# SSD scan: intra-chunk decay exponent built on the Vector engine from a stored negated cumulative sum

A Trainium2 kernel in Tile, reviewed for correctness before it was run.

## The reference

~~~python
import math
import jax, jax.numpy as jnp
from jax import lax
import numpy as np
D_MODEL = 1024
BATCH = 1
SEQ = 2048
DEPTH = 1
N_META = 16
D_SSD = D_MODEL
SSD_HEAD_DIM = 64
SSD_HEADS = D_SSD // SSD_HEAD_DIM
SSD_GROUPS = 4
SSD_STATE = 128
SSD_CONV_K = 4
SSD_CHUNK = 128
SSD_CONV_DIM = D_SSD + 2 * SSD_GROUPS * SSD_STATE
GLA_HEADS = 4
GLA_DK = D_MODEL // 2
GLA_DV = D_MODEL
GLA_HEAD_K = GLA_DK // GLA_HEADS
GLA_HEAD_V = GLA_DV // GLA_HEADS
GLA_GATE_RANK = 16
GLA_GATE_TEMP = 16.0
GLA_CHUNK = 64
N_BRANCH = 2
D_BRANCH = D_MODEL
IN_WIDTHS = (
    D_SSD,
    SSD_CONV_DIM,
    SSD_HEADS,
    GLA_DK,
    GLA_DK,
    GLA_DV,
    GLA_DV,
    GLA_GATE_RANK,
    N_BRANCH * D_MODEL,
)
N_IN = sum(IN_WIDTHS)
EPS = 1e-6
kernel_name = "hybrid_ssd_gla_gated_merge"
def rmsnorm(x, w):
    xf = x.astype(jnp.float32)
    y = xf * lax.rsqrt(jnp.mean(xf * xf, axis=-1, keepdims=True) + EPS)
    return (y * w).astype(x.dtype)
def split_cols(t, widths):
    out, start = [], 0
    for w in widths:
        out.append(t[..., start:start + w])
        start += w
    return out
def causal_depthwise_conv(x, w, b):
    k = w.shape[0]
    out = lax.conv_general_dilated(
        x, w[:, None, :].astype(x.dtype), window_strides=(1,), padding=[(k - 1, 0)],
        dimension_numbers=('NWC', 'WIO', 'NWC'), feature_group_count=x.shape[-1])
    return out + b
def ssd_chunked(x, dt, a, bmat, cmat, chunk, state0):
    b, l, h, p = x.shape
    n = bmat.shape[-1]
    nc = l // chunk
    xc = x.reshape(b, nc, chunk, h, p)
    bc = bmat.reshape(b, nc, chunk, h, n)
    cc = cmat.reshape(b, nc, chunk, h, n)
    dtc = dt.reshape(b, nc, chunk, h)
    da = (dt * a.astype(jnp.float32)).reshape(b, nc, chunk, h).transpose(0, 3, 1, 2)
    da_cum = jnp.cumsum(da, axis=-1)
    causal = jnp.tril(jnp.ones((chunk, chunk), dtype=bool))
    seg = da_cum[..., :, None] - da_cum[..., None, :]
    decay = jnp.exp(jnp.where(causal, seg, -jnp.inf))
    scores = jnp.einsum('bzthn,bzshn->bhzts', cc, bc)
    y_diag = jnp.einsum('bhzts,bzsh,bzshp->bzthp', scores * decay, dtc, xc)
    decay_to_end = jnp.exp(da_cum[..., -1:] - da_cum)
    states = jnp.einsum('bzshn,bhzs,bzsh,bzshp->bzhpn', bc, decay_to_end, dtc, xc)
    chunk_decay = jnp.exp(da_cum[..., -1])
    def step(s, inp):
        st, dec = inp
        return dec[..., None, None] * s + st, s
    final, prev = lax.scan(step, state0,
                           (states.transpose(1, 0, 2, 3, 4), chunk_decay.transpose(2, 0, 1)))
    prev = prev.transpose(1, 0, 2, 3, 4)
    y_off = jnp.einsum('bzthn,bzhpn,bhzt->bzthp', cc, prev, jnp.exp(da_cum))
    return (y_diag + y_off).reshape(b, l, h, p), final
def gla_chunked(q, k, v, log_a, chunk, state0):
    b, l, h, dk = q.shape
    nc = l // chunk
    def to_chunks(t):
        return t.reshape(b, nc, chunk, h, t.shape[-1]).transpose(1, 0, 3, 2, 4)
    qc, kc, vc = to_chunks(q), to_chunks(k), to_chunks(v)
    gc = jnp.cumsum(to_chunks(log_a).astype(jnp.float32), axis=3)
    causal = jnp.tril(jnp.ones((chunk, chunk), dtype=bool))[:, :, None]
    def step(s, inp):
        qi, ki, vi, gi = inp
        o_inter = jnp.einsum('bhtk,bhkv->bhtv', qi * jnp.exp(gi), s)
        rel = gi[:, :, :, None, :] - gi[:, :, None, :, :]
        rel = jnp.exp(jnp.where(causal, rel, -jnp.inf))
        att = jnp.einsum('bhtk,bhsk,bhtsk->bhts', qi, ki, rel)
        o_intra = jnp.einsum('bhts,bhsv->bhtv', att, vi)
        g_last = gi[:, :, -1]
        k_dec = ki * jnp.exp(g_last[:, :, None, :] - gi)
        s_new = jnp.exp(g_last)[..., None] * s + jnp.einsum('bhsk,bhsv->bhkv', k_dec, vi)
        return s_new, o_inter + o_intra
    final, o = lax.scan(step, state0, (qc, kc, vc, gc))
    return o.transpose(1, 0, 3, 2, 4).reshape(b, l, h, vc.shape[-1]), final
def hybrid_layer(hres, norm_w, w_in, conv_w, conv_b, dt_bias, a_log, d_skip, ssd_norm_w,
                 gla_gate_w2, gla_gate_b, gla_norm_w, w_branch, w_out):
    b, l, _ = hres.shape
    m = N_META
    u = rmsnorm(hres, norm_w)
    proj = jnp.einsum('bld,dn->bln', u, w_in)
    z, xbc, dt_raw, q, k, v, g_gla, a_lr, merge_g = split_cols(proj, IN_WIDTHS)
    xbc = jax.nn.silu(causal_depthwise_conv(xbc, conv_w, conv_b))
    xs, bm, cm = split_cols(xbc, (D_SSD, SSD_GROUPS * SSD_STATE, SSD_GROUPS * SSD_STATE))
    xs = xs.reshape(b, l, SSD_HEADS, SSD_HEAD_DIM)
    rep = SSD_HEADS // SSD_GROUPS
    bm = jnp.repeat(bm.reshape(b, l, SSD_GROUPS, SSD_STATE), rep, axis=2)
    cm = jnp.repeat(cm.reshape(b, l, SSD_GROUPS, SSD_STATE), rep, axis=2)
    dt = jax.nn.softplus((dt_raw + dt_bias).astype(jnp.float32))
    a = -jnp.exp(a_log.astype(jnp.float32))
    s0 = jnp.zeros((b, SSD_HEADS, SSD_HEAD_DIM, SSD_STATE), jnp.float32)
    y_m, s_m = ssd_chunked(xs[:, :m], dt[:, :m], a, bm[:, :m], cm[:, :m], N_META, s0)
    y_r, _ = ssd_chunked(xs[:, m:], dt[:, m:], a, bm[:, m:], cm[:, m:], SSD_CHUNK, s_m)
    y = jnp.concatenate([y_m, y_r], axis=1) + d_skip[:, None] * xs
    y = y.reshape(b, l, D_SSD) * jax.nn.silu(z)
    y_ssd = rmsnorm(y.reshape(b, l, SSD_GROUPS, D_SSD // SSD_GROUPS),
                    ssd_norm_w.reshape(SSD_GROUPS, -1)).reshape(b, l, D_SSD)
    q = q.reshape(b, l, GLA_HEADS, GLA_HEAD_K) * (GLA_HEAD_K ** -0.5)
    k = k.reshape(b, l, GLA_HEADS, GLA_HEAD_K)
    v = v.reshape(b, l, GLA_HEADS, GLA_HEAD_V)
    gate_logit = jnp.einsum('blr,rk->blk', a_lr, gla_gate_w2) + gla_gate_b
    log_a = (jax.nn.log_sigmoid(gate_logit.astype(jnp.float32)) / GLA_GATE_TEMP)
    log_a = log_a.reshape(b, l, GLA_HEADS, GLA_HEAD_K)
    st0 = jnp.zeros((b, GLA_HEADS, GLA_HEAD_K, GLA_HEAD_V), jnp.float32)
    o_m, st_m = gla_chunked(q[:, :m], k[:, :m], v[:, :m], log_a[:, :m], N_META, st0)
    o_r, _ = gla_chunked(q[:, m:], k[:, m:], v[:, m:], log_a[:, m:], GLA_CHUNK, st_m)
    o = rmsnorm(jnp.concatenate([o_m, o_r], axis=1), gla_norm_w)
    y_gla = o.reshape(b, l, GLA_DV) * jax.nn.silu(g_gla)
    branches = jnp.stack([y_ssd.astype(y_gla.dtype), y_gla], axis=2)
    branch_proj = jnp.einsum('blnc,ncd->blnd', branches, w_branch)
    gates = jax.nn.sigmoid(merge_g.reshape(b, l, N_BRANCH, D_MODEL))
    merged = jnp.sum(gates * branch_proj, axis=2)
    return hres + jnp.einsum('bld,de->ble', merged, w_out)
def setup_inputs(seed: int = 0) -> dict:
    key = jax.random.key(seed)
    ks = jax.random.split(key, 16)
    f32 = jnp.float32
    nrm = jax.random.normal
    x = nrm(ks[0], (BATCH, SEQ, D_MODEL), f32)
    meta_tokens = nrm(ks[1], (N_META, D_MODEL), f32)
    norm_w = 1.0 + 0.02 * nrm(ks[2], (DEPTH, D_MODEL), f32)
    w_in = nrm(ks[3], (DEPTH, D_MODEL, N_IN), f32) * D_MODEL ** -0.5
    conv_w = nrm(ks[4], (DEPTH, SSD_CONV_K, SSD_CONV_DIM), f32) * SSD_CONV_K ** -0.5
    conv_b = 0.02 * nrm(ks[5], (DEPTH, SSD_CONV_DIM), f32)
    dt_init = jnp.exp(jax.random.uniform(ks[6], (DEPTH, SSD_HEADS), f32,
                                         minval=math.log(1e-3), maxval=math.log(1e-1)))
    dt_bias = dt_init + jnp.log(-jnp.expm1(-dt_init))
    a_log = jnp.log(jax.random.uniform(ks[7], (DEPTH, SSD_HEADS), f32, minval=1.0, maxval=16.0))
    d_skip = 1.0 + 0.1 * nrm(ks[8], (DEPTH, SSD_HEADS), f32)
    ssd_norm_w = 1.0 + 0.02 * nrm(ks[9], (DEPTH, D_SSD), f32)
    gla_gate_w2 = nrm(ks[10], (DEPTH, GLA_GATE_RANK, GLA_DK), f32) * GLA_GATE_RANK ** -0.5
    gla_gate_b = 0.5 * nrm(ks[11], (DEPTH, GLA_DK), f32)
    gla_norm_w = 1.0 + 0.02 * nrm(ks[12], (DEPTH, GLA_HEAD_V), f32)
    w_branch = nrm(ks[13], (DEPTH, N_BRANCH, D_BRANCH, D_MODEL), f32) * D_BRANCH ** -0.5
    w_out = nrm(ks[14], (DEPTH, D_MODEL, D_MODEL), f32) * D_MODEL ** -0.5
    final_norm_w = 1.0 + 0.02 * nrm(ks[15], (D_MODEL,), f32)
    return {"x": x, "meta_tokens": meta_tokens, "norm_w": norm_w, "w_in": w_in,
            "conv_w": conv_w, "conv_b": conv_b, "dt_bias": dt_bias, "a_log": a_log,
            "d_skip": d_skip, "ssd_norm_w": ssd_norm_w, "gla_gate_w2": gla_gate_w2,
            "gla_gate_b": gla_gate_b, "gla_norm_w": gla_norm_w, "w_branch": w_branch,
            "w_out": w_out, "final_norm_w": final_norm_w}
def reference(x, meta_tokens, norm_w, w_in, conv_w, conv_b, dt_bias, a_log, d_skip, ssd_norm_w,
              gla_gate_w2, gla_gate_b, gla_norm_w, w_branch, w_out, final_norm_w):
    b = x.shape[0]
    meta = jnp.broadcast_to(meta_tokens.astype(x.dtype)[None], (b, N_META, D_MODEL))
    h = jnp.concatenate([meta, x], axis=1)
    for i in range(DEPTH):
        h = hybrid_layer(h, norm_w[i], w_in[i], conv_w[i], conv_b[i], dt_bias[i], a_log[i],
                         d_skip[i], ssd_norm_w[i], gla_gate_w2[i], gla_gate_b[i], gla_norm_w[i],
                         w_branch[i], w_out[i])
    return rmsnorm(h, final_norm_w)[:, N_META:]
_drawn_inputs = setup_inputs
def setup_inputs(seed=0):
    import zlib
    import numpy as np
    out = dict(_drawn_inputs(seed))
    spreads = {}
    factors = {'norm_w': 3.013,
     'conv_b': 19.448,
     'ssd_norm_w': 200.0,
     'gla_norm_w': 106.192,
     'final_norm_w': 23.433,
     'd_skip': 62.073}
    for name, (base, spread) in spreads.items():
        noise = np.random.default_rng([zlib.crc32(name.encode()), seed]).standard_normal(out[name].shape)
        drawn = base * np.exp(spread * noise) if base else spread * noise
        out[name] = __import__('jax').numpy.asarray(drawn.astype(out[name].dtype))
    for name, factor in factors.items():
        out[name] = (out[name] * factor).astype(out[name].dtype)
    return out
~~~

## The kernel before

This version passed the check below.

Parts that the change does not touch are left out, as marked.

~~~python
from contextlib import ExitStack
import concourse.bass as bass
import concourse.tile as tile
from concourse import mybir
from concourse._compat import with_exitstack
F32 = mybir.dt.float32
F32R = mybir.dt.float32r
BF16 = mybir.dt.bfloat16
U8 = mybir.dt.uint8
AF = mybir.ActivationFunctionType
ALU = mybir.AluOpType
P = 128
D = 1024
KT = 8
META = 16
BLK = 512
NCH = BLK // P
SG = 4
GH = 4
NH = 16
EPS = 1e-6
NWR = 4
NSQ = 5
NT4 = 5
NACT = 8
NC1 = 6
LEVELS = (64, 32, 16, 8, 4, 2)
NMSK = len(LEVELS) + 1
QSCALE = 128.0 ** -0.5
ITEMP = 1.0 / 16.0
T_SSD = 0
T_GLA = 16
T_GATE = 32
@with_exitstack
def trunk_kernel(ctx: ExitStack, tc: tile.TileContext, xm, xmt, w_feat, w_tok, w_zm, w_br, w_o,
# ... lines 36 to 40 left out
    def mk(pool, shape, dt, tag, **kw):
        cnt[0] += 1
        return pool.tile(shape, dt, tag=tag, name=f"{tag}_{cnt[0]}", **kw)
    base = ctx.enter_context(tc.tile_pool(name="base", bufs=1))
    wdram = ctx.enter_context(tc.tile_pool(name="wdram", bufs=1, space=bass.MemoryType.DRAM))
    dpool = ctx.enter_context(tc.tile_pool(name="dpool", bufs=2, space=bass.MemoryType.DRAM))
    mhalf = base.tile([P, 4], F32, name="mhalf")
    nc.vector.memset(mhalf, -0.5)
    def left(name):
        return wdram.tile([P, BLK], F32, tag=name, name=name, bufs=1)
    u_left = [[left(f"u_{b}_{kt}") for kt in range(KT)] for b in range(nblk)]
    y_left = [[[left(f"y{n}_{b}_{kt}") for kt in range(KT)] for b in range(nblk)] for n in range(2)]
    HB = BLK // 2
    UNIT = 2 * BLK
    nsb = seq // UNIT
    def make_sums(pool, tag, nb, braw, sums, j, c, store):
# ... lines 57 to 62 left out
        for o, x, y in ((b11, b12, b11), (b12, b22, b12), (b22, b22, b11), (b21, b21, b22)):
            nc.gpsimd.tensor_tensor(o, x, y, op=ALU.subtract)
        if store is None:
            for dst, src in zip(sums, pair):
                late_store(dst[j][:, :, cs], src, 2)
# ... lines 68 to 75 left out
    def new_sums(name):
        return [[wdram.tile([P, 2, BLK], F32, tag=f"{name}_t{i}_{j}", name=f"{name}_t{i}_{j}", bufs=1)
# ... lines 78 to 98 left out
    upool = first.enter_context(tc.tile_pool(name="upool", bufs=2))
    wpool = first.enter_context(tc.tile_pool(name="wpool", bufs=3))
    bpool = first.enter_context(tc.tile_pool(name="bpool", bufs=1))
    wk = first.enter_context(tc.tile_pool(name="wk", bufs=2))
    sm = first.enter_context(tc.tile_pool(name="sm", bufs=4))
    const = first.enter_context(tc.tile_pool(name="const", bufs=1))
    pj = first.enter_context(tc.tile_pool(name="pj", bufs=3, space=bass.MemoryType.PSUM))
    pt = first.enter_context(tc.tile_pool(name="pt", bufs=3, space=bass.MemoryType.PSUM))
    pc = first.enter_context(tc.tile_pool(name="pc", bufs=2, space=bass.MemoryType.PSUM))
    def bank(pool, tag):
        return mk(pool, [P, 512], F32, tag)
    cst = const.tile([P, 4, P], F32, name="cst")
# ... lines 111 to 113 left out
    pv = const.tile([P, 118], F32, name="pv")
# ... lines 115 to 121 left out
    ones_r = const.tile([P, P], F32R, name="ones_r")
# ... lines 123 to 126 left out
    s_ssd = const.tile([P, SG, 256], F32, name="s_ssd")
    s_gla = const.tile([P, GH, 256], F32, name="s_gla")
    tails = const.tile([P, 16, 3], F32, name="tails")
    nc.vector.memset(tails, 0.0)
    kept, unsaved = {}, []
    def load_w(key, src):
# ... lines 133 to 136 left out
        else:
# ... lines 138 to 144 left out
            kept[key] = wdram.tile([P, 2, n], F32, tag="k_" + key, name="k_" + key, bufs=1)
# ... lines 146 to 155 left out
    def proj_feat(key, src, segs, moving):
# ... lines 157 to 164 left out
        return pss
    def proj_tok(key, src, u, starts, banks, width=256, per=2, sub=None):
        nq = KT // per
        opened = set()
        for q0 in range(0, nq, 2):
# ... lines 170 to 172 left out
            for i, ((bk, ps), a) in enumerate(zip(banks, starts)):
                c0 = sub if sub is not None and i >= NCH else 0
                for k2 in range(2 * per):
                    kt = q0 * per + k2
                    h, lo = ws[k2 // per]
                    cs = slice(k2 % per * width + c0, (k2 % per + 1) * width)
                    accum(ps[:, c0:width], tuple(t[:, kt, a:a + P] for t in u),
                          (h[:, cs], lo[:, cs]), bk not in opened, kt == KT - 1, skip_group_check=True)
                    opened.add(bk)
    def halves_of(pool, tag):
        bks = [bank(pool, tag) for _ in range(2)]
        return bks, [(i // 2, bks[i // 2][:, i % 2 * 256:(i % 2 + 1) * 256]) for i in range(4)]
    def rstd_of(ssq, n, scale):
        r = mk(sm, [P, 4], F32, "rstd")
        nc.vector.tensor_scalar(r[:, :n], ssq, scale, EPS, op0=ALU.mult, op1=ALU.add)
        nc.gpsimd.tensor_tensor(r[:, :n], r[:, :n], mhalf[:, :n], op=ALU.pow)
        return r
# ... lines 190 to 206 left out
    def first_u():
# ... lines 208 to 217 left out
        for kt in range(KT):
            nc.scalar.activation(sq[kt // 2][:, kt % 2], xs[kt], AF.Square)
            if kt:
                nc.vector.tensor_tensor(total, total, sq[kt // 2][:, kt % 2], op=ALU.add)
        at = [META + c * P for c in range(NCH)] + [0]
        n = len(at)
# ... lines 224 to 227 left out
        nc.vector.tensor_scalar(r, ps[:, :2 * n].rearrange("p (i two) -> p i two", two=2)[:, :, 0], 1.0 / D, EPS,
                                op0=ALU.mult, op1=ALU.add)
        nc.gpsimd.tensor_tensor(r, r, mhalf[:, 0:1].to_broadcast([P, n]), op=ALU.pow)
        rb, rm = bank(pt, "pt"), bank(pt, "pt")
# ... lines 232 to 234 left out
        nc.tensor.matmul(rm[:, :META], r[:META, NCH:].to_broadcast([META, P]), ident[:META, :META],
                         start=True, stop=True)
        rbc = mk(wk, [P, 3 + META + BLK], F32, "cin")[:, :tt]
        nc.scalar.activation(rbc[:, :META], rm[:, :META], AF.Copy)
        nc.scalar.activation(rbc[:, META:], rb, AF.Copy)
        scale_u(0, xs[0], rbc)
        for kt in range(KT):
            if kt + 1 < KT:
                scale_u(kt + 1, xs[kt + 1], rbc)
            to_u(0, kt, xs[kt], uh, ul)
        return uh, ul
    def load_u(b):
        row0 = META + b * BLK
        uh, ul = u_pair(BLK)
        def rows_rstd(r0, n):
            ss = mk(sm, [P, 1], F32, "ss")
            s2 = mk(sm, [P, 2], F32, "ss2")
            for i in range(2):
                xt = mk(wk, [P, META + BLK], F32, "acc")[:, :BLK]
                nc.sync.dma_start(xt, xm[r0:r0 + n, i * BLK:(i + 1) * BLK])
                nc.scalar.activation(xt, xt, AF.Square, accum_out=s2[:, i:i + 1])
            nc.vector.tensor_tensor(ss, s2[:, 0:1], s2[:, 1:2], op=ALU.add)
            r = mk(sm, [P, 1], F32, "rs1")
            nc.vector.tensor_scalar(r[:n], ss[:n], 1.0 / D, EPS, op0=ALU.mult, op1=ALU.add)
            nc.gpsimd.tensor_tensor(r[:n], r[:n], mhalf[:n, 0:1], op=ALU.pow)
            return r
        rs = []
        for c in range(NCH):
            rs.append(rows_rstd(row0 + c * P, P))
            yield
        rb = bank(pt, "pt")
        for c in range(NCH):
            nc.tensor.matmul(rb[:, c * P:(c + 1) * P], rs[c].to_broadcast([P, P]), ident, start=True, stop=True)
        rbc = mk(wk, [P, 3 + META + BLK], F32, "cin")[:, :BLK]
        nc.scalar.activation(rbc, rb, AF.Copy)
        yield
        for kt in range(KT):
            xk = mk(wk, [P, META + BLK], F32, "acc")[:, :BLK]
            nc.sync.dma_start(xk, xmt[:, kt, row0:row0 + BLK])
            scale_u(kt, xk, rbc)
            to_u(b, kt, xk, uh, ul)
            yield
        return uh, ul
    next_u = {}
    def fetch_u(b):
        next_u[b] = yield from load_u(b)
    with tc.manual_schedule(engines={mybir.EngineType.Activation, mybir.EngineType.DVE}):
        next_u[0] = first_u()
    nc.sync.dma_start(cst[:, 2:], cf32[:, 2:])
    hv = const.tile([P, 2, NH], F32, name="hv")
    nc.sync.dma_start(hv, hvec)
    hcw = const.tile([P, 16, 4], F32, name="hcw")
    nc.vector.tensor_scalar(hcw, conv_w, 0.5, None, op0=ALU.mult)
    hcb = const.tile([P, 16], F32, name="hcb")
    nc.vector.tensor_scalar(hcb, conv_b, 0.5, None, op0=ALU.mult)
    hsw = const.tile([P, 8], F32, name="hsw")
    nc.vector.tensor_scalar(hsw, ssd_w, 0.5, None, op0=ALU.mult)
    hgw = const.tile([P, 2], F32, name="hgw")
    nc.vector.tensor_scalar(hgw, gla_w, 0.5, None, op0=ALU.mult)
    nega = const.tile([P, NH], F32, name="nega")
    nc.scalar.activation(nega, hv[:, 1], AF.Exp)
    nc.vector.tensor_scalar(nega, nega, -1.0, None, op0=ALU.mult)
    w2r = mk(wk, [P, META + BLK], F32, "acc")[:48, :512]
    for i in range(3):
        nc.sync.dma_start(w2r[16 * i:16 * i + 16, :], gw2)
    w2 = const.tile([48, 512], F32R, name="w2")
    nc.scalar.activation(w2, w2r, AF.Copy)
    nc.vector.tensor_tensor(w2[32:48], w2r[32:48], w2[32:48].bitcast(F32), op=ALU.subtract)
    msk = const.tile([P, NMSK, P], U8, name="msk")
    mstg = mk(wk, [P, D], F32, "tok4", bufs=NT4)[:, :NMSK * P]
    nc.sync.dma_start(mstg, cmsk)
    nc.vector.tensor_copy(msk.rearrange("p l t -> p (l t)"), mstg)
    class Block:
        pass
    def new_block(b, u):
        o = Block()
        o.b, o.u = b, u
        o.m0 = META if b == 0 else 0
        o.tt = o.m0 + BLK
        o.segs_all = [(0, o.tt // 2), (o.tt // 2, o.tt // 2)] if b == 0 else [(0, BLK)]
        o.segs_real = [(o.m0, BLK)]
        o.starts = [o.m0 + c * P for c in range(NCH)]
        o.chunks = ([(0, META)] if o.m0 else []) + [(a, P) for a in o.starts]
        o.ci0 = 1 if o.m0 else 0
        o.nck = len(o.chunks)
        for nm in ("tkd", "tkc", "wde", "ecu", "dec"):
            setattr(o, nm, mk(bpool, [P, 5, NH], F32, nm, bufs=1))
        o.cumd = mk(dpool, [NH, BLK], F32, "cumd")
        o.g_all = mk(bpool, [P, GH, META + BLK], F32, "g_all")
        o.alr = mk(bpool, [P, 5, 48], F32, "alr")
        o.mov = lambda kt, a, n: tuple(t[:, kt, a:a + n] for t in u)
        return o
    def dt_chain(o, psd):
        m0, nck, ci0 = o.m0, o.nck, o.ci0
        tkd, tkc, wde, ecu, dec = o.tkd, o.tkc, o.wde, o.ecu, o.dec
        def t80(tag):
            return mk(sm, [P, 5, NH], F32, tag, bufs=1)[:, :nck]
        x = t80("dx")
        for i in range(nck):
            nc.vector.tensor_tensor(x[:, i], psd[i][:, 256:272], hv[:, 0], op=ALU.add)
            nc.scalar.activation(
                o.alr[:, i].rearrange("p (r c) -> p r c", c=16),
                psd[i][:, 272:288].unsqueeze(1).to_broadcast([P, 3, 16]), AF.Copy)
        e = t80("de")
        nc.scalar.activation(e, x, AF.Abs)
        nc.scalar.activation(e, e, AF.Exp, scale=-1.0)
        w1 = t80("dw")
        nc.vector.tensor_scalar(w1, e, 1.0, None, op0=ALU.add)
        ln = t80("dl")
        nc.scalar.activation(ln, w1, AF.Ln)
        nc.vector.scalar_tensor_tensor(e, w1, 1.0, e, op0=ALU.subtract, op1=ALU.subtract)
        nc.vector.tensor_tensor(ln, ln, e, op=ALU.subtract)
        dt = tkd[:, :nck]
        nc.vector.scalar_tensor_tensor(dt, x, 0.0, ln, op0=ALU.max, op1=ALU.add)
        nc.vector.tensor_tensor(x, dt, nega.unsqueeze(1).to_broadcast([P, nck, NH]), op=ALU.mult)
        yield
        ps = bank(pt, "pt")
        nc.tensor.matmul(ps[:, :nck * NH], tri, x.rearrange("p c h -> p (c h)"), start=True, stop=True)
        nc.vector.tensor_copy(tkc[:, :nck].rearrange("p c h -> p (c h)"), ps[:, :nck * NH])
        ps = bank(pt, "pt")
        if m0:
            nc.tensor.matmul(ps[:, :NH], ones[:META], x[:META, 0], start=True, stop=True)
        nc.tensor.matmul(ps[:, ci0 * NH:nck * NH], ones, x[:, ci0:].rearrange("p c h -> p (c h)"),
                         start=True, stop=True)
        psv = ps[:, :nck * NH].rearrange("p (c h) -> p c h", h=NH)
        nc.scalar.activation(dec[:, :nck], psv, AF.Exp)
        nc.vector.tensor_tensor(wde[:, :nck], psv, tkc[:, :nck], op=ALU.subtract)
        nc.vector.tensor_scalar(wde[:, :nck], wde[:, :nck], 0.0, None, op0=ALU.min)
        nc.scalar.activation(wde[:, :nck], wde[:, :nck], AF.Exp)
        nc.vector.tensor_tensor(wde[:, :nck], wde[:, :nck], dt, op=ALU.mult)
        nc.scalar.activation(ecu[:, :nck], tkc[:, :nck], AF.Exp)
        yield
        ps = bank(pt, "pt")
        for c in range(NCH):
            nc.tensor.transpose(ps[:NH, c * P:(c + 1) * P], tkc[:, ci0 + c], ident)
        cr = mk(wk, [P, 3 + META + BLK], F32, "cin")[:NH, :BLK]
        nc.scalar.activation(cr, ps[:NH], AF.Copy)
        nc.scalar.dma_start(o.cumd, cr)
    def gates(o):
        m0, tt, chunks, g_all = o.m0, o.tt, o.chunks, o.g_all
        ast = mk(wk, [P, META + BLK], F32R, "act", bufs=NACT)[:48, :tt]
        for a, n in ([(0, META), (m0, BLK)] if m0 else [(0, BLK)]):
            ps = bank(pt, "pt")
            for i, (ca, cn) in enumerate(chunks):
                if a <= ca < a + n:
                    nc.tensor.transpose(ps[:48, ca - a:ca - a + cn], o.alr[:cn, i], ident[:cn, :cn])
            nc.scalar.activation(ast[:, a:a + n], ps[:48, :n], AF.Copy)
            nc.vector.tensor_tensor(ast[:32, a:a + n], ps[:32, :n], ast[:32, a:a + n].bitcast(F32),
                                    op=ALU.subtract)
            nc.scalar.activation(ast[:16, a:a + n], ps[:16, :n], AF.Copy)
        yield
        for h2 in range(0, GH, 2):
            gmt = mk(wk, [P, 2, META + BLK], F32, "tok4", bufs=NT4)
            for h in (h2, h2 + 1):
                gm = gmt[:, h % 2, :tt]
                gb = gate_b[:, h:h + 1]
                for i, (a, n) in enumerate(o.segs_all):
                    ps = bank(*((pt, "pt") if i else (pj, "pj")))
                    nc.tensor.matmul(ps[:, :n], w2[:, h * P:(h + 1) * P], ast[:, a:a + n],
                                     start=True, stop=True)
                    nc.vector.tensor_scalar(gm[:, a:a + n], ps[:, :n], gb, 0.0, op0=ALU.add, op1=ALU.min)
                    nc.scalar.activation(g_all[:, h, a:a + n], ps[:, :n], AF.Abs, bias=gb)
            ga = g_all[:, h2:h2 + 2, :tt]
            nc.scalar.activation(ga, ga, AF.Exp, scale=-1.0)
            nc.scalar.activation(ga, ga, AF.Ln, bias=1.0)
            yield
            for h in (h2, h2 + 1):
                nc.vector.tensor_tensor(gmt[:, h % 2, :tt], gmt[:, h % 2, :tt], g_all[:, h, :tt], op=ALU.subtract)
                for a, n in chunks:
                    nc.vector.tensor_tensor_scan(g_all[:, h, a:a + n], ones[:, :n], gmt[:, h % 2, a:a + n], 0.0,
                                                 op0=ALU.mult, op1=ALU.add)
                yield
    def ssd_proj(o, g):
        m0, tt = o.m0, o.tt
        feats = []
        zs = mk(wk, [P, NCH, 256], F32, "tok4", bufs=NT4)
        if g == 0:
            pss = [bank(*pl) for pl in [(pj, "pj")] * 3 + [(pt, "pt")] + ([(pc, "pc")] if m0 else [])]
            yield from proj_tok("zm", w_zm, o.u, o.starts + [0] * o.ci0, list(enumerate(pss)), 288, 1, 256)
            begin(dt_chain(o, pss[NCH:] + pss[:NCH]))
            done = [(ps[:, :256], zs[:, c]) for c, ps in enumerate(pss[:NCH])]
        else:
            pss, places = halves_of(pj, "pj")
            yield from proj_tok(f"z{g}", w_tok[g], o.u, o.starts, places)
            done = [(ps, zs[:, 2 * r:2 * r + 2].rearrange("p c f -> p (c f)")) for r, ps in enumerate(pss)]
        for ps, dst in done:
            nc.scalar.activation(dst, ps, AF.Tanh, scale=0.5)
            nc.vector.scalar_tensor_tensor(dst, dst, 1.0, ps, op0=ALU.add, op1=ALU.mult)
        yield
        for j in range(4):
            ti = g * 4 + j
            pss = proj_feat(f"s{ti}", w_feat[T_SSD + ti], o.segs_all, o.mov)
            cin = mk(wk, [P, 3 + META + BLK], F32, "cin")
            acc = mk(wk, [P, META + BLK], F32, "acc")[:, :tt]
            nc.scalar.activation(cin[:, 0:3], tails[:, ti, :], AF.Copy)
            for ps, (a, n) in zip(pss, o.segs_all):
                nc.scalar.activation(cin[:, 3 + a:3 + a + n], ps[:, :n], AF.Copy)
                nc.scalar.activation(acc[:, a:a + n], ps[:, :n], AF.Identity, scale=hcw[:, ti, 3:4],
                                     bias=hcb[:, ti:ti + 1])
            nc.gpsimd.tensor_copy(tails[:, ti, :], cin[:, tt:tt + 3])
            for k in range(3):
                nc.vector.scalar_tensor_tensor(acc, cin[:, k:k + tt], hcw[:, ti, k:k + 1], acc,
                                               op0=ALU.mult, op1=ALU.add)
            f = mk(wk, [P, META + BLK], F32, "act", bufs=NACT)
            nc.scalar.activation(f[:, :tt], acc, AF.Tanh)
            nc.vector.scalar_tensor_tensor(f[:, :tt], f[:, :tt], 1.0, acc, op0=ALU.add, op1=ALU.mult)
            feats.append(f)
            yield
        begin(ssd_scan(o, g, feats, zs))
    cbs = {}
    def fetch_cb(o, g, c):
        cbs[g, c] = cb = mk(wk, [P, 4, P], F32, "cb", bufs=3)
        nc.scalar.dma_start(cb, o.cumd[4 * g:4 * g + 4, c * P:(c + 1) * P].unsqueeze(0).to_broadcast([P, 4, P]))
    def ssd_scan(o, g, feats, zs):
        m0, ci0 = o.m0, o.ci0
        tkd, tkc, wde, ecu, dec = o.tkd, o.tkc, o.wde, o.ecu, o.dec
        x0, x1, bf, cf = feats
        fetch_cb(o, g, 0)
        fetch_cb(o, g, 1)
        yield
        hs = slice(4 * g, 4 * g + 4)
        def hb(t, n):
            return t.unsqueeze(2).to_broadcast([n, 4, 64])
        if m0:
            ps = bank(pt, "pt")
            for j, f in enumerate((x0, x1, bf)):
                nc.tensor.transpose(ps[:META, j * P:(j + 1) * P], f[:, :META], ident)
            xw = mk(wk, [P, 4, 64], F32, "c1", bufs=NC1)
            nc.vector.tensor_tensor(xw[:META], ps[:META, :256].rearrange("p (a c) -> p a c", c=64),
                                    hb(wde[:META, 0, hs], META), op=ALU.mult)
            btm = mk(wk, [P, P], F32, "bt")
            nc.scalar.activation(btm[:META], ps[:META, 256:384], AF.Copy)
        def meta_state():
            ps = bank(pc, "pc")
            nc.tensor.matmul(ps[:, :256], btm[:META], xw[:META].rearrange("p a c -> p (a c)"),
                             start=True, stop=True)
            nc.vector.tensor_copy(s_ssd[:, g], ps[:, :256])
        sc = bank(pc, "pc")
        for c in range(NCH):
            a = m0 + c * P
            nc.tensor.matmul(sc[:, c * P:(c + 1) * P], bf[:, a:a + P], cf[:, a:a + P], start=True, stop=True)
        scm = mk(wk, [P, NCH, P], F32, "sq", bufs=NSQ)
        nc.vector.tensor_tensor(scm, sc.rearrange("p (c t) -> p c t", t=P),
                                tri.unsqueeze(1).to_broadcast([P, NCH, P]), op=ALU.mult)
        yt = mk(wk, [P, NCH, 256], F32, "tok4", bufs=NT4)
        ssq = mk(sm, [P, 4], F32, "ssq")
        held = {}
        def before(c):
            a = m0 + c * P
            ci = ci0 + c
            if c + 2 < NCH:
                fetch_cb(o, g, c + 2)
            cb = cbs.pop((g, c))
            ps = bank(pt, "pt")
            for j, f in enumerate((x0, x1, bf)):
                nc.tensor.transpose(ps[:, j * P:(j + 1) * P], f[:, a:a + P], ident)
            px = ps[:, :256].rearrange("p (h c) -> p h c", c=64)
            xdt = mk(wk, [P, 4, 64], F32, "c1", bufs=NC1)
            nc.vector.tensor_tensor(xdt, px, hb(tkd[:, ci, hs], P), op=ALU.mult)
            xw = mk(wk, [P, 4, 64], F32, "c1", bufs=NC1)
            nc.vector.tensor_tensor(xw, px, hb(wde[:, ci, hs], P), op=ALU.mult)
            nc.vector.tensor_tensor(yt[:, c].rearrange("p (h c) -> p h c", c=64), px,
                                    hb(d_skip[:, hs], P), op=ALU.mult)
            bt = mk(wk, [P, P], F32, "bt")
            nc.scalar.activation(bt, ps[:, 256:384], AF.Copy)
            dm = mk(wk, [P, 4, P], F32, "sq", bufs=NSQ)
            for h in range(4):
                nc.scalar.activation(dm[:, h], cb[:, h], AF.Relu, scale=-1.0,
                                     bias=tkc[:, ci, 4 * g + h:4 * g + h + 1])
            nc.scalar.activation(dm, dm, AF.Exp, scale=-1.0)
            nc.vector.tensor_tensor(dm, dm, scm[:, c].unsqueeze(1).to_broadcast([P, 4, P]), op=ALU.mult)
            held[c] = xdt, xw, bt, dm
        def after(c):
            a = m0 + c * P
            ci = ci0 + c
            xdt, xw, bt, dm = held.pop(c)
            py = bank(pc, "pc")
            for h in range(4):
                nc.tensor.matmul(py[:, h * 64:(h + 1) * 64], dm[:, h], xdt[:, h], start=True, stop=True)
            nc.tensor.matmul(py[:, 256:512], cf[:, a:a + P], s_ssd[:, g], start=True, stop=True)
            pst = bank(pc, "pc")
            nc.tensor.matmul(pst[:, :256], bt, xw.rearrange("p a c -> p (a c)"), start=True, stop=True)
            sv = s_ssd[:, g].rearrange("p (h c) -> p h c", c=64)
            nc.gpsimd.tensor_tensor(sv, sv, hb(dec[:, ci, hs], P), op=ALU.mult)
            nc.vector.tensor_tensor(s_ssd[:, g], s_ssd[:, g], pst[:, :256], op=ALU.add)
            yo = mk(wk, [P, 4, 64], F32, "c1", bufs=NC1)
            nc.vector.tensor_tensor(yo, py[:, 256:512].rearrange("p (h c) -> p h c", c=64),
                                    hb(ecu[:, ci, hs], P), op=ALU.mult)
            yof = yo.rearrange("p a c -> p (a c)")
            nc.vector.tensor_tensor(yof, yof, py[:, 0:256], op=ALU.add)
            nc.vector.tensor_tensor(yof, yof, yt[:, c], op=ALU.add)
            nc.vector.tensor_tensor(yt[:, c], yof, zs[:, c], op=ALU.mult)
            jk = mk(wk, [P, 256], BF16, "junk", bufs=1)
            nc.scalar.activation(jk, yt[:, c], AF.Square, accum_out=ssq[:, c:c + 1])
        before(0)
        yield
        if m0:
            meta_state()
            yield
        for c in range(1, NCH):
            before(c)
            after(c - 1)
            yield
        after(NCH - 1)
        yield
        r = rstd_of(ssq, 4, 1.0 / 1024)
        for c in range(NCH):
            nc.scalar.activation(yt[:, c], yt[:, c], AF.Identity, scale=r[:, c:c + 1])
        yield
        for j in range(2):
            ps = bank(pt, "pt")
            for c in range(NCH):
                nc.tensor.transpose(ps[:, c * P:(c + 1) * P], yt[:, c, j * P:(j + 1) * P], ident)
            yo = mk(wk, [P, BLK], F32, "gg", bufs=4)
            nc.scalar.activation(yo, ps, AF.Identity, scale=hsw[:, 2 * g + j:2 * g + j + 1])
            nc.scalar.dma_start(y_left[0][o.b][2 * g + j], yo)
    def gla_keys(o, h):
        t0 = T_GLA + 4 * h
        qs = mk(wk, [P, META + BLK], F32, "act", bufs=NACT)
        ps, = proj_feat(f"g{t0}", w_feat[t0], o.segs_real, o.mov)
        nc.scalar.activation(qs[:, :BLK], ps, AF.Copy, scale=QSCALE)
        yield
        kf = mk(wk, [P, META + BLK], F32, "act", bufs=NACT)
        for ps, (a, n) in zip(proj_feat(f"g{t0 + 1}", w_feat[t0 + 1], o.segs_all, o.mov), o.segs_all):
            nc.scalar.activation(kf[:, a:a + n], ps[:, :n], AF.Copy)
        return qs, kf
    def gla_values(o, h):
        m0 = o.m0
        vh = mk(wk, [P, NCH, 256], F32R, "tok4", bufs=NT4)
        vl = mk(wk, [P, NCH, 256], F32R, "tok4", bufs=NT4)
        vm = None
        pss, places = halves_of(pj, "pj")
        if m0:
            vm = mk(wk, [P, 256], F32, "c1", bufs=NC1)[:META]
            pv5 = bank(pt, "pt")
            places.append((2, pv5[:, :256]))
        yield from proj_tok(f"v{h}", w_tok[SG + h], o.u, o.starts + [0] * o.ci0, places)
        if m0:
            nc.scalar.activation(vm, pv5[:META, :256], AF.Copy)
        for r, ps in enumerate(pss):
            split(*[t[:, 2 * r:2 * r + 2].rearrange("p c f -> p (c f)") for t in (vh, vl)], ps)
        return (vh, vl), vm
    def gla_gates(o, h, gs):
        t0 = T_GLA + 4 * h
        for j in range(2):
            ps, = proj_feat(f"g{t0 + 2 + j}", w_feat[t0 + 2 + j], o.segs_real, o.mov)
            gg = mk(wk, [P, BLK], F32, "gg", bufs=4)
            nc.scalar.activation(gg, ps, AF.Tanh, scale=0.5)
            nc.vector.scalar_tensor_tensor(gg, gg, 1.0, ps, op0=ALU.add, op1=ALU.mult)
            gs.append(gg)
            yield
    def gla_proj(o, h):
        got = {"gs": []}
        keys = yield from gla_keys(o, h)
        last = o.b == nblk - 1
# ... lines 590 to 608 left out
    def gla_scan(o, h, qs, kf, got):
# ... lines 610 to 616 left out
        gl = mk(sm, [P, NCH + 1], F32, "gl")
        nc.scalar.activation(gl[:, :NCH], grc[:, :, P - 1], AF.Copy, scale=ITEMP)
        if m0:
            nc.scalar.activation(gl[:, NCH:], gf[:, META - 1:META], AF.Copy, scale=ITEMP)
            nc.scalar.activation(kd[:, :META], gf[:, :META], AF.Exp, scale=-ITEMP, bias=gl[:, NCH:])
        for c in range(NCH):
            cs = slice(m0 + c * P, m0 + (c + 1) * P)
            nc.scalar.activation(kd[:, cs], gf[:, cs], AF.Exp, scale=-ITEMP, bias=gl[:, c:c + 1])
        nc.vector.tensor_tensor(kd[:, :tt], kd[:, :tt], kf[:, :tt], op=ALU.mult)
        egl = mk(sm, [P, NCH], F32, "egl")
        nc.scalar.activation(egl, gl[:, :NCH], AF.Exp)
        qg = mk(wk, [P, META + BLK], F32, "act", bufs=NACT)[:, :BLK]
        nc.scalar.activation(qg, gr, AF.Exp, scale=ITEMP)
        nc.vector.tensor_tensor(qg, qg, q, op=ALU.mult)
        xa = mk(wk, [P, 2, P], F32, "c1", bufs=NC1)
        kqs = {}
        def level_in(half):
# ... lines 634 to 642 left out
            nc.vector.tensor_tensor(
                ex.rearrange("p (b s) -> p b s", s=2 * half), gr.rearrange("p (b s) -> p b s", s=2 * half),
                view(gr)[:, :, 0, half - 1:half].to_broadcast([P, nb, 2 * half]), op=ALU.subtract)
            nc.scalar.activation(ev[:, :, 0], ev[:, :, 0], AF.Exp, scale=-ITEMP)
            nc.scalar.activation(ev[:, :, 1], ev[:, :, 1], AF.Exp, scale=ITEMP)
            nc.vector.tensor_tensor(view(kq)[:, :, 0], ev[:, :, 0], view(k)[:, :, 0], op=ALU.mult)
            for i in range(2):
# ... lines 650 to 695 left out
        for i in range(2):
            eo = pn[:, :, :, 1 - i]
            nc.vector.tensor_tensor(eo, halves(gr)[:, :, i, :, 1], halves(gr)[:, :, i, :, 0], op=ALU.subtract)
        nc.scalar.activation(pn, pn, AF.Exp, scale=ITEMP)
        for i in range(2):
            eo = pn[:, :, :, 1 - i]
# ... lines 702 to 736 left out
        for c in range(NCH):
# ... lines 738 to 742 left out
            nc.vector.scalar_tensor_tensor(s_gla[:, h], s_gla[:, h], egl[:, c:c + 1], po[:, 256:],
                                           op0=ALU.mult, op1=ALU.add)
            nc.scalar.activation(ot[:, c], po[:, :256], AF.Copy)
            jk = mk(wk, [P, 256], BF16, "junk", bufs=1)
# ... lines 747 to 750 left out
        for c in range(NCH):
            nc.scalar.activation(ot[:, c], ot[:, c], AF.Identity, scale=r[:, c:c + 1])
        yield
        gs = got["gs"]
# ... lines 755 to 792 left out
    def pool2(name, bufs, **kw):
        return second.enter_context(tc.tile_pool(name=name, bufs=bufs, reuse_waits="tile", **kw))
# ... lines 795 to 804 left out
    m_left = [[wdram.tile([P, 4, BLK], F32, tag=f"m_{b}_{j}", name=f"m_{b}_{j}", bufs=1) for j in range(2)]
              for b in range(nblk)]
    USES = {2: (0, 0), 5: (1, 1), 4: (1, 0), 3: (0, 1)}
# ... lines 808 to 812 left out
    class Stage:
        def __init__(self, name, key, npairs, araw, use, fetch=None, ahead=0):
            self.name, self.npairs, self.araw, self.use = name, npairs, araw, use
            self.fetch, self.ahead = fetch, ahead
# ... lines 817 to 830 left out
        def load_a(self, n):
# ... lines 832 to 839 left out
            s1, s2, s4 = [mk(rpl, [P, 4, P], F32, "as", bufs=6) for _ in range(3)]
            nc.gpsimd.tensor_tensor(s1, a21, a22, op=ALU.add)
            nc.gpsimd.tensor_tensor(s2, s1, a11, op=ALU.subtract)
            nc.gpsimd.tensor_tensor(a21, a11, a21, op=ALU.subtract)
# ... lines 844 to 870 left out
    def total(ps, snap):
        if snap is None:
            return ps
        nc.vector.tensor_tensor(snap, snap, ps, op=ALU.add)
        return snap
    def gate_stage(s):
        def use(n, i, t, ps, snap):
            x = total(ps, snap)
            th = io() if snap is None else snap
            nc.scalar.activation(th, x, AF.Tanh, scale=0.5)
            store(g_left[2 * s + t][2 * n + i], th)
        return Stage(f"gate{s}", ("g", s), 8,
                     lambda n, i, j: w_feat[T_GATE + 2 * n + i, :, j * BLK:(j + 1) * BLK].rearrange(
                         "p (k c) -> p k c", c=P), use)
    def branch_stage(s, nb):
# ... lines 886 to 892 left out
        def use(n, i, t, ps, snap):
            d, b = 2 * n + i, 2 * s + t
            th, *part = got.pop((n, i, t))
            x = total(ps, snap)
            nc.vector.scalar_tensor_tensor(th, th, 1.0, x, op0=ALU.add, op1=ALU.mult)
            if nb == 0:
                store(p_left[b][d], th)
            else:
                nc.vector.tensor_tensor(part[0], part[0], th, op=ALU.add)
                store(m_left[b][d // 4][:, d % 4], part[0])
        return Stage(f"br{nb}{s}", ("b", nb, s), 4,
                     lambda n, i, j: w_br[nb * 8 + 2 * n + i, :, j * BLK:(j + 1) * BLK].rearrange(
                         "p (k c) -> p k c", c=P), use, fetch, 3 - nb)
    def out_stage():
# ... lines 907 to 911 left out
        def use(n, i, t, ps, snap):
            r0 = (2 * n + i) * P
            r = res[n, i, t]
            done.add((n, i, t))
            x = total(ps, snap)
            nc.vector.scalar_tensor_tensor(r, x, 0.5, r, op0=ALU.mult, op1=ALU.add)
            if (n, i) not in ssq:
                ssq[n, i] = mk(spl, [P, 2], F32, "ssf")
            jk = mk(spl, [P, BLK], BF16, "junk", bufs=1)
            nc.scalar.activation(jk, r, AF.Square, accum_out=ssq[n, i][:, t:t + 1])
            if (n, i, 1 - t) in done:
# ... lines 923 to 925 left out
                q = ssq[n, i]
                nc.vector.tensor_tensor(q[:, 0:1], q[:, 0:1], q[:, 1:2], op=ALU.add)
                nc.vector.tensor_scalar(q[:, 0:1], q[:, 0:1], 1.0 / D, EPS, op0=ALU.mult, op1=ALU.add)
                nc.gpsimd.tensor_tensor(q[:, 0:1], q[:, 0:1], mhalf[:, 0:1], op=ALU.pow)
                for hf in range(2):
# ... lines 931 to 940 left out
    PS = (1, 2, 6, 7, 5, 3, 4)
# ... lines 942 to 946 left out
    AHEAD, LOAD = 5, 7.5
# ... lines 948 to 967 left out
    spots = [g + 9 + 5 * k for g in begun_at for k in range(8)]
    late_sums = [make_sums(opl, "io", 8, *sums[key], j, c, None) for key in late for j in range(4) for c in range(2)]
    for pos, gen in zip(spots, late_sums):
        for k in range(2):
            at(pos + 2 * k, lambda gen=gen: next(gen, None))
    def run(i):
        for _, _, fn in sorted(todo.get(i, []), key=lambda e: e[0]):
# ... lines 975 to 983 left out
def _layout(inputs):
# ... lines 985 to 1011 left out
    cf32[:, 0] = np.eye(P)
    cf32[:, 1] = idx[None, :] >= idx[:, None]
    row, col = idx[:, None], idx[None, :]
    cf32[:, 2] = col > row
    cf32[:, 3] = col < row
# ... lines 1017 to 1023 left out
    cw = np.asarray(inputs["conv_w"])[0]
    cb = np.asarray(inputs["conv_b"])[0]
    order = []
    for g in range(SG):
        order += [2 * g, 2 * g + 1, 8 + g, 12 + g]
    cw_t = cw.reshape(4, 16, P)[:, order].transpose(2, 1, 0).reshape(P, 64)
    cb_t = cb.reshape(16, P)[order].T
    d_skip = np.broadcast_to(np.asarray(inputs["d_skip"])[0][None], (P, NH))
    pvec = np.concatenate([pcol(np.asarray(inputs["norm_w"])[0]), cw_t, cb_t,
                           pcol(np.asarray(inputs["ssd_norm_w"])[0]), pcol(np.asarray(inputs["gla_norm_w"])[0]),
                           pcol(np.asarray(inputs["gla_gate_b"])[0]), d_skip], axis=1)
    hvec = np.stack([np.asarray(inputs["dt_bias"])[0], np.asarray(inputs["a_log"])[0]])
    hvec = np.broadcast_to(hvec[None], (P, 2, NH))
    xmt = np.ascontiguousarray(xm.T.reshape(KT, P, -1).transpose(1, 0, 2))
    return {"xm": xm, "xmt": xmt, "w_feat": w_feat, "w_tok": w_tok, "w_zm": w_zm, "w_br": w_br, "w_o": w_o, "cf32": cf32, "cmsk": cmsk.reshape(P, -1),
            "pvec": pvec, "fnw": np.asarray(inputs["final_norm_w"])[None], "hvec": hvec,
            "gw2": np.asarray(inputs["gla_gate_w2"])[0]}
def kernel(**inputs):
# ... lines 1042 to 1046 left out
    for name, a in _layout(inputs).items():
        a = _np.ascontiguousarray(a)
        arrays[f"in_{name}"] = a
        args.append(nc.dram_tensor(f"in_{name}", a.shape, mybir.dt.from_np(a.dtype), kind="ExternalInput").ap())
    shape = inputs["x"].shape
    args.append(nc.dram_tensor("out_h", shape[1:], F32, kind="ExternalOutput").ap())
# ... lines 1053 to 1057 left out
~~~

## The change

The intra-chunk decay matrix needs exp(min(cum[t] − cum[s], 0)) for each head. The old code formed it on ScalarE with four Relu activations per chunk, followed by an Exp with scale −1. The new code stores −cum once per block in a small tile `ntc` and forms min(cb + ntc, 0) with a two-op `tensor_scalar` on VectorE. ScalarE is left with one plain Exp per chunk, which relieves it in the scan.

~~~diff
--- before.py
+++ after.py
@@ -316,9 +316,9 @@
         o.starts = [o.m0 + c * P for c in range(NCH)]
         o.chunks = ([(0, META)] if o.m0 else []) + [(a, P) for a in o.starts]
         o.ci0 = 1 if o.m0 else 0
         o.nck = len(o.chunks)
-        for nm in ("tkd", "tkc", "wde", "ecu", "dec"):
+        for nm in ("tkd", "tkc", "ntc", "wde", "ecu", "dec"):
             setattr(o, nm, mk(bpool, [P, 5, NH], F32, nm, bufs=1))
         o.cumd = mk(dpool, [NH, BLK], F32, "cumd")
         o.g_all = mk(bpool, [P, GH, META + BLK], F32, "g_all")
         o.alr = mk(bpool, [P, 5, 48], F32, "alr")
@@ -350,8 +350,9 @@
         yield
         ps = bank(pt, "pt")
         nc.tensor.matmul(ps[:, :nck * NH], tri, x.rearrange("p c h -> p (c h)"), start=True, stop=True)
         nc.vector.tensor_copy(tkc[:, :nck].rearrange("p c h -> p (c h)"), ps[:, :nck * NH])
+        nc.vector.tensor_scalar(o.ntc[:, :nck], tkc[:, :nck], -1.0, None, op0=ALU.mult)
         ps = bank(pt, "pt")
         if m0:
             nc.tensor.matmul(ps[:, :NH], ones[:META], x[:META, 0], start=True, stop=True)
         nc.tensor.matmul(ps[:, ci0 * NH:nck * NH], ones, x[:, ci0:].rearrange("p c h -> p (c h)"),
@@ -498,11 +499,11 @@
             bt = mk(wk, [P, P], F32, "bt")
             nc.scalar.activation(bt, ps[:, 256:384], AF.Copy)
             dm = mk(wk, [P, 4, P], F32, "sq", bufs=NSQ)
             for h in range(4):
-                nc.scalar.activation(dm[:, h], cb[:, h], AF.Relu, scale=-1.0,
-                                     bias=tkc[:, ci, 4 * g + h:4 * g + h + 1])
-            nc.scalar.activation(dm, dm, AF.Exp, scale=-1.0)
+                nc.vector.tensor_scalar(dm[:, h], cb[:, h], o.ntc[:, ci, 4 * g + h:4 * g + h + 1], 0.0,
+                                        op0=ALU.add, op1=ALU.min)
+            nc.scalar.activation(dm, dm, AF.Exp)
             nc.vector.tensor_tensor(dm, dm, scm[:, c].unsqueeze(1).to_broadcast([P, 4, P]), op=ALU.mult)
             held[c] = xdt, xw, bt, dm
         def after(c):
             a = m0 + c * P
~~~

## The check

The check is the build for the chip, then a run in the instruction-level simulator with its race detector on. The run must end, and the outputs must be finite and agree with the reference within bounds. The ways it can end:

A. it passes
B. a data race: two accesses to the same memory (SBUF, PSUM or DRAM) that nothing orders, a PSUM bank conflict among them
C. a semaphore race: a wait that different increments can meet, or an increment or clear that is not ordered with a wait and can change what the wait sees
D. deadlock or hang: instructions wait on each other for ever, whether the build finds the cycle, the simulator stops, or the run times out
E. NaN or inf turns up in an output or on the way
F. wrong values: finite, but they differ from the reference by more than the check allows
G. a read of memory that was never written or still holds another tile's data, or an access out of bounds
H. the build refuses the kernel: no space, an operand or instruction that the hardware rules do not allow, or a check of the builder such as low-precision accumulation
I. the chip stops the program with an error

## The review, before the run

**Algebra.** The old value is exp(−relu(tkc − cb)). The new value is exp(min(cb − tkc, 0)), which is the same function. Negation in fp32 is exact, and cb + (−tkc) rounds once, as the old fma with scale −1 did. The dropped `scale=-1.0` on Exp matches the changed sign of `dm`. For t < s the difference is clipped to 0, Exp gives 1, and `scm` supplies the zero mask. No overflow path appears.

**Operand forms.** `o.ntc[:, ci, 4 * g + h:4 * g + h + 1]` is a [P, 1] fp32 pointer scalar with an immediate 0.0 beside it, under add then min. `gates` already builds this form: `tensor_scalar(gm[...], ps[:, :n], gb, 0.0, op0=ALU.add, op1=ALU.min)`. `dm[:, h]` and `cb[:, h]` are both [128, 128] fp32. All operands start at partition 0, and there is only one tensor input, so the Vector quadrant hazard does not arise.

**Initialisation of `ntc`.** It is written over `[:, :nck]` directly after `tkc[:, :nck]`, from that same range. Block 0 has nck = 5 and ci = 1..4. Later blocks have nck = 4 and ci = 0..3. Every index read lies inside the written range. Column 4 is unwritten in later blocks but is not read there. The source is finite on all 128 rows, because `proj_tok` computes 128 rows even for the meta start.

**Reuse of `ntc` (bufs=1).** Block b+1 writes it in `dt_chain`; block b last reads it in `before(3)` of its last group. `tkd` has one buffer too, is read in the same `before(c)` by the `xdt` multiply, and is written earlier in `dt_chain`. Any code order that works for `tkd` works for `ntc`. The name also becomes the tag, so no slot is shared with another tile.

**`cb` (bufs=3).** The DMA still writes it from the ACT queue, but its reader is now DVE, so its release crosses engines. The framework tracks both the DMA-to-read dependency and the release. `before(c)` holds c, c+1 and c+2, which is three slots, and c−1 was read in the previous trip. The count is unchanged.

**`dm` (tag `sq`, NSQ = 5).** Its first write moves from ACT to DVE but stays at the same place in the code. Exp on ACT, the mask multiply on DVE and the matmuls follow through the same tile, so each crossing is a tracked dependency.

**Deadlock over slots.** First writes within a tag follow code order. The earliest unissued instruction therefore finds its slot free whenever plain code order is feasible. The change alters engines, not that order, and the only new tag follows `tkd`. No cycle is added.

**Races and semaphores.** No hand-written semaphore or wait is touched. The new DVE read-after-write from `tkc` to `ntc`, and from `ntc` to `dm`, is on one engine but still tracked by tile. PSUM use is unchanged: `ntc` reads the SBUF copy `tkc`, so no bank gains a reader.

**Port contention.** An fp32 SBUF-to-SBUF `tensor_scalar` can enter the two-port mode and block GpSimd, which the Trainium skill's SBUF page describes as an exclusive lock. This costs time, not correctness.

**Space: the least trusted place.** `ntc` adds 5·16·4 = 320 bytes per partition while the first-phase pools are open. The visible large items are:
- the two u pairs, about 67.6 KB if each half is 8·528·4;
- `act`, 8·2112 = 16.9 KB;
- `tok4`, 5·4224 = 21.1 KB;
- `sq`, 10.2 KB;
- `g_all`, 8.4 KB;
- `gg`, 8.2 KB;
- `cb` and `c1`, 6.1 KB each;
- the weights, perhaps 36 KB.

With the remaining tiles and constants the sum comes near the roughly 213 KB usable. The weight pool's tiles are in the omitted lines, so the margin is an estimate. An overflow needs less than about 0.3 KB of slack.

A 87%, B 1%, C 0.5%, D 2.5%, E 0.5%, F 1.5%, G 1%, H 5.5%, I 0.5%.

Forecast: A

## The result

The version passed the check. It also gave the right result on a Trainium2 chip.

## An earlier try

An earlier version of this change produced NaN or inf:

~~~text
NonfiniteError: dt.float32@cb_103_986_set:[[512, 128], [1, 128]]_acted has 5220 nonfinite elements, 31.8603515625%
~~~

From that version to this one:

~~~diff
--- before.py
+++ after.py
@@ -311,28 +311,28 @@
         o.b, o.u = b, u
         o.m0 = META if b == 0 else 0
         o.tt = o.m0 + BLK
         o.segs_all = [(0, o.tt // 2), (o.tt // 2, o.tt // 2)] if b == 0 else [(0, BLK)]
         o.segs_real = [(o.m0, BLK)]
         o.starts = [o.m0 + c * P for c in range(NCH)]
         o.chunks = ([(0, META)] if o.m0 else []) + [(a, P) for a in o.starts]
         o.ci0 = 1 if o.m0 else 0
         o.nck = len(o.chunks)
-        for nm in ("tkd", "ntc", "wde", "ecu", "dec"):
+        for nm in ("tkd", "tkc", "ntc", "wde", "ecu", "dec"):
             setattr(o, nm, mk(bpool, [P, 5, NH], F32, nm, bufs=1))
         o.cumd = mk(dpool, [NH, BLK], F32, "cumd")
         o.g_all = mk(bpool, [P, GH, META + BLK], F32, "g_all")
         o.alr = mk(bpool, [P, 5, 48], F32, "alr")
         o.mov = lambda kt, a, n: tuple(t[:, kt, a:a + n] for t in u)
         return o
     def dt_chain(o, psd):
         m0, nck, ci0 = o.m0, o.nck, o.ci0
-        tkd, ntc, wde, ecu, dec = o.tkd, o.ntc, o.wde, o.ecu, o.dec
+        tkd, tkc, wde, ecu, dec = o.tkd, o.tkc, o.wde, o.ecu, o.dec
         def t80(tag):
             return mk(sm, [P, 5, NH], F32, tag, bufs=1)[:, :nck]
         x = t80("dx")
         for i in range(nck):
             nc.vector.tensor_tensor(x[:, i], psd[i][:, 256:272], hv[:, 0], op=ALU.add)
             nc.scalar.activation(
                 o.alr[:, i].rearrange("p (r c) -> p r c", c=16),
                 psd[i][:, 272:288].unsqueeze(1).to_broadcast([P, 3, 16]), AF.Copy)
         e = t80("de")
@@ -344,38 +344,38 @@
         nc.scalar.activation(ln, w1, AF.Ln)
         nc.vector.scalar_tensor_tensor(e, w1, 1.0, e, op0=ALU.subtract, op1=ALU.subtract)
         nc.vector.tensor_tensor(ln, ln, e, op=ALU.subtract)
         dt = tkd[:, :nck]
         nc.vector.scalar_tensor_tensor(dt, x, 0.0, ln, op0=ALU.max, op1=ALU.add)
         nc.vector.tensor_tensor(x, dt, nega.unsqueeze(1).to_broadcast([P, nck, NH]), op=ALU.mult)
         yield
         ps = bank(pt, "pt")
         nc.tensor.matmul(ps[:, :nck * NH], tri, x.rearrange("p c h -> p (c h)"), start=True, stop=True)
-        nc.vector.tensor_scalar(ntc[:, :nck].rearrange("p c h -> p (c h)"), ps[:, :nck * NH], -1.0, None,
-                                op0=ALU.mult)
+        nc.vector.tensor_copy(tkc[:, :nck].rearrange("p c h -> p (c h)"), ps[:, :nck * NH])
+        nc.vector.tensor_scalar(o.ntc[:, :nck], tkc[:, :nck], -1.0, None, op0=ALU.mult)
         ps = bank(pt, "pt")
         if m0:
             nc.tensor.matmul(ps[:, :NH], ones[:META], x[:META, 0], start=True, stop=True)
         nc.tensor.matmul(ps[:, ci0 * NH:nck * NH], ones, x[:, ci0:].rearrange("p c h -> p (c h)"),
                          start=True, stop=True)
         psv = ps[:, :nck * NH].rearrange("p (c h) -> p c h", h=NH)
         nc.scalar.activation(dec[:, :nck], psv, AF.Exp)
-        nc.vector.tensor_tensor(wde[:, :nck], psv, ntc[:, :nck], op=ALU.add)
+        nc.vector.tensor_tensor(wde[:, :nck], psv, tkc[:, :nck], op=ALU.subtract)
         nc.vector.tensor_scalar(wde[:, :nck], wde[:, :nck], 0.0, None, op0=ALU.min)
         nc.scalar.activation(wde[:, :nck], wde[:, :nck], AF.Exp)
         nc.vector.tensor_tensor(wde[:, :nck], wde[:, :nck], dt, op=ALU.mult)
-        nc.scalar.activation(ecu[:, :nck], ntc[:, :nck], AF.Exp, scale=-1.0)
+        nc.scalar.activation(ecu[:, :nck], tkc[:, :nck], AF.Exp)
         yield
         ps = bank(pt, "pt")
         for c in range(NCH):
-            nc.tensor.transpose(ps[:NH, c * P:(c + 1) * P], ntc[:, ci0 + c], ident)
+            nc.tensor.transpose(ps[:NH, c * P:(c + 1) * P], tkc[:, ci0 + c], ident)
         cr = mk(wk, [P, 3 + META + BLK], F32, "cin")[:NH, :BLK]
-        nc.scalar.activation(cr, ps[:NH], AF.Copy, scale=-1.0)
+        nc.scalar.activation(cr, ps[:NH], AF.Copy)
         nc.scalar.dma_start(o.cumd, cr)
     def gates(o):
         m0, tt, chunks, g_all = o.m0, o.tt, o.chunks, o.g_all
         ast = mk(wk, [P, META + BLK], F32R, "act", bufs=NACT)[:48, :tt]
         for a, n in ([(0, META), (m0, BLK)] if m0 else [(0, BLK)]):
             ps = bank(pt, "pt")
             for i, (ca, cn) in enumerate(chunks):
                 if a <= ca < a + n:
                     nc.tensor.transpose(ps[:48, ca - a:ca - a + cn], o.alr[:cn, i], ident[:cn, :cn])
@@ -442,19 +442,19 @@
             feats.append(f)
             yield
         begin(ssd_scan(o, g, feats, zs))
     cbs = {}
     def fetch_cb(o, g, c):
         cbs[g, c] = cb = mk(wk, [P, 4, P], F32, "cb", bufs=3)
         nc.scalar.dma_start(cb, o.cumd[4 * g:4 * g + 4, c * P:(c + 1) * P].unsqueeze(0).to_broadcast([P, 4, P]))
     def ssd_scan(o, g, feats, zs):
         m0, ci0 = o.m0, o.ci0
-        tkd, ntc, wde, ecu, dec = o.tkd, o.ntc, o.wde, o.ecu, o.dec
+        tkd, tkc, wde, ecu, dec = o.tkd, o.tkc, o.wde, o.ecu, o.dec
         x0, x1, bf, cf = feats
         fetch_cb(o, g, 0)
         fetch_cb(o, g, 1)
         yield
         hs = slice(4 * g, 4 * g + 4)
         def hb(t, n):
             return t.unsqueeze(2).to_broadcast([n, 4, 64])
         if m0:
             ps = bank(pt, "pt")
@@ -494,21 +494,22 @@
             nc.vector.tensor_tensor(xdt, px, hb(tkd[:, ci, hs], P), op=ALU.mult)
             xw = mk(wk, [P, 4, 64], F32, "c1", bufs=NC1)
             nc.vector.tensor_tensor(xw, px, hb(wde[:, ci, hs], P), op=ALU.mult)
             nc.vector.tensor_tensor(yt[:, c].rearrange("p (h c) -> p h c", c=64), px,
                                     hb(d_skip[:, hs], P), op=ALU.mult)
             bt = mk(wk, [P, P], F32, "bt")
             nc.scalar.activation(bt, ps[:, 256:384], AF.Copy)
             dm = mk(wk, [P, 4, P], F32, "sq", bufs=NSQ)
             for h in range(4):
-                nc.scalar.activation(dm[:, h], cb[:, h], AF.Exp, bias=ntc[:, ci, 4 * g + h:4 * g + h + 1])
-            nc.vector.scalar_tensor_tensor(dm, dm, 1.0, scm[:, c].unsqueeze(1).to_broadcast([P, 4, P]),
-                                           op0=ALU.min, op1=ALU.mult)
+                nc.vector.tensor_scalar(dm[:, h], cb[:, h], o.ntc[:, ci, 4 * g + h:4 * g + h + 1], 0.0,
+                                        op0=ALU.add, op1=ALU.min)
+            nc.scalar.activation(dm, dm, AF.Exp)
+            nc.vector.tensor_tensor(dm, dm, scm[:, c].unsqueeze(1).to_broadcast([P, 4, P]), op=ALU.mult)
             held[c] = xdt, xw, bt, dm
         def after(c):
             a = m0 + c * P
             ci = ci0 + c
             xdt, xw, bt, dm = held.pop(c)
             py = bank(pc, "pc")
             for h in range(4):
                 nc.tensor.matmul(py[:, h * 64:(h + 1) * 64], dm[:, h], xdt[:, h], start=True, stop=True)
             nc.tensor.matmul(py[:, 256:512], cf[:, a:a + P], s_ssd[:, g], start=True, stop=True)
~~~

## Which parts matter

Each of these was run through the same check:

- the change without its part at lines 354 to 354 (from `ps = bank(pt, "pt")`) of the kernel before: was refused by the build ("  line 1053, in kernel: with tile.TileContext(nc, schedule_with_timeline_sim=True) as tc:")
- the change without its part at lines 502 to 504 (from `nc.scalar.activation(dm[:, h], cb[:, h], AF.Relu, scale=-1.0,`) of the kernel before: passed the check

## Why

The risky part is the range of the Exp argument. `cb[:, h]` holds cum[t] along the free axis, and the pointer scalar adds −cum[s] for partition s. Since `nega` is negative and `dt` is a softplus, cum falls with position, so cum[t] − cum[s] is positive wherever t < s. Once that difference passes about 88.7, fp32 exp overflows.

The new code clips first: `op0=ALU.add, op1=ALU.min` with 0.0, then `nc.scalar.activation(dm, dm, AF.Exp)`. No argument exceeds 0, so each result lies in [0, 1]. `scm`, already masked by `tri`, then removes the t < s half.

The earlier try shows the slip. It ran `AF.Exp, bias=ntc[...]` straight on `cb[:, h]` and applied `op0=ALU.min` with 1.0 afterwards. On paper min(exp(d), 1) equals exp(min(d, 0)). The tool reported 5220 non-finite elements in an activation result over a `cb` plane. The pattern [[512, 128], [1, 128]] is one head's 128×128 plane, and 5220 of 16384 is the printed 31.86 %. The strict t < s triangle has 8128 elements, so the count fits overflow in its far part. A later min with 1 could have made the values finite, but the check stops at infinities on the way. That try also derived the other `dt_chain` values from a negated sum. The message points at the Exp on `cb` and not at those, though they were not tried alone.

The signs agree. The old pair was Relu of tkc − cb, then Exp with scale −1. The new pair is min(cb − tkc, 0), then Exp with scale 1. Keeping `scale=-1.0` would have turned decay into growth (not run).

`o.ntc[:, :nck]` is written right after `tkc[:, :nck]`, from the same range. Block 0 has nck = 5 and reads ci = 1..4; later blocks have nck = 4 and read ci = 0..3. Without the write at line 354 the build refused the kernel. The printed line gives only the place where the context is opened, so the likely reason, a tile read but never written, is an inference.

`ntc` has one buffer. The next block's write must wait for the last read in `before(c)`. `tkd` has the same buffer count, is written in the same `dt_chain` and is read in the same `before(c)`, and the old version passed with it. `tkc` stays as a separate tile for `wde`, `ecu` and the transposes.

`cb` has three buffers and now a DVE reader. Within one scan, only the DMA for chunk 3, issued from the ACT queue in `before(1)`, needs the slot of an earlier chunk, chunk 0. The last readers of that slot are the `tensor_scalar` group in `before(0)`, earlier in code order, which itself needs only earlier work. After the kernel's first scan, the first three DMAs of a scan take slots left by an earlier scan. These waits point backwards in code order, and neither the build nor the run found a cycle.

Space was open in the review. With the edit at 502–504 left out, `ntc` is still allocated and written and the kernel passes. The full version passes too, so the 320 bytes per partition fit.

The runs do not settle the remaining slack in SBUF or the speed. Leaving out the name-list hunk alone was not run.

## On a chip

This version also gave the right result on a Trainium2 chip, so correctness there rests on that run; whether the scan became faster is not shown. The new fp32 SBUF-to-SBUF `tensor_scalar` can enter a two-port mode and hold the port pair that GpSimd shares (the Trainium skill, "SBUF — State Buffer"), a cost in time that neither result measures.

## The review in hindsight

The forecast was right. The deciding step is under "Algebra": "For t < s the difference is clipped to 0, Exp gives 1, and `scm` supplies the zero mask." The earlier try supports the view that clipping before the Exp is what keeps values finite.

The review added to this only "No overflow path appears." It put no number on the unclipped difference, nor said that a clamp after Exp would be equal in algebra and still fail. It named space as "the least trusted place" because the weight tiles are in omitted lines. The order of clamp and Exp was the more fragile point. The initialisation trace, nck = 5 with ci = 1..4 and nck = 4 with ci = 0..3, was sound, and the comparison of `ntc` with `tkd` closed the reuse question by code already known to pass.

## What to carry to other kernels

When a decay or mask expression is rearranged, keep the clamp before the exponential: clamping the result is equal on paper but produces infinities on the way wherever the half that the mask later discards has differences above about 88.7 in fp32. Work out the sign and size of the argument in the half that the mask later discards. For a new per-block tile, compare it with a sibling of the same buffer count, writer and reader that already passes, and check that the written range covers every index read in each kind of block.
